# A change to a kernel

A Trainium2 kernel in raw Bass. Each change is traced through the code before it is run; then its result is given, and at the end why.

## The inputs

From the reference program:

~~~python
D_MODEL = 1024
BATCH = 1
SEQ = 512
DEPTH = 1
F32 = jnp.float32
EPS = 1e-6
NEG_INF = -1e30
N_BRANCH = 4
BRANCH_W = D_MODEL // 2
HEAD_DIM = 64
Q_BLOCK = 128
DA_HEADS = BRANCH_W // (2 * HEAD_DIM)
CONV_W = 3
POOL_WINDOWS = (2, 4, 8, 16)
N_POOL = len(POOL_WINDOWS)
POOL_GROUP = BRANCH_W // N_POOL
SW_WINDOW = 128
SW_Q_HEADS = BRANCH_W // HEAD_DIM
SW_KV_HEADS = 2
SW_REP = SW_Q_HEADS // SW_KV_HEADS
PEER_HEADS = 8
PEER_NKEYS = 128
PEER_EXPERTS = PEER_NKEYS * PEER_NKEYS
PEER_DKEY = 256
PEER_TOPK = 16
PEER_CHUNK = 128
COL_SIZES = (
    DA_HEADS * 2 * HEAD_DIM, DA_HEADS * 2 * HEAD_DIM, DA_HEADS * 2 * HEAD_DIM,
    BRANCH_W, BRANCH_W, BRANCH_W,
    BRANCH_W,
    SW_Q_HEADS * HEAD_DIM, SW_KV_HEADS * HEAD_DIM, SW_KV_HEADS * HEAD_DIM,
    N_BRANCH * D_MODEL,
)
IN_COLS = sum(COL_SIZES)
SPLIT_POINTS = tuple(int(v) for v in np.cumsum(COL_SIZES)[:-1])
kernel_name = 'hybrid_gated_parallel_mixers_peer'
_drawn_inputs = setup_inputs
def setup_inputs(seed: int = 0) -> dict:
    key = jax.random.key(seed)
    ks = jax.random.split(key, 24)
    L, D = DEPTH, D_MODEL
    def nrm(k, shape, scale):
        return jax.random.normal(k, shape, F32) * scale
    return {
        'x': nrm(ks[0], (BATCH, SEQ, D), 1.0),
        'c': nrm(ks[1], (BATCH, D), 1.0),
        'w_ada': nrm(ks[2], (L, D, 6 * D), 0.5 * D ** -0.5),
        'b_ada': nrm(ks[3], (L, 6 * D), 0.01),
        'g_norm1': 1.0 + nrm(ks[4], (L, D), 0.02),
        'w_in': nrm(ks[5], (L, D, IN_COLS), D ** -0.5),
        'lam_q1': nrm(ks[6], (L, HEAD_DIM), 0.1),
        'lam_k1': nrm(ks[7], (L, HEAD_DIM), 0.1),
        'lam_q2': nrm(ks[8], (L, HEAD_DIM), 0.1),
        'lam_k2': nrm(ks[9], (L, HEAD_DIM), 0.1),
        'g_subln': 1.0 + nrm(ks[10], (L, 2 * HEAD_DIM), 0.02),
        'conv_w': nrm(ks[11], (L, CONV_W, BRANCH_W), CONV_W ** -0.5),
        'w_pool': nrm(ks[12], (L, N_POOL, POOL_GROUP, POOL_GROUP), POOL_GROUP ** -0.5),
        'pool_scale': 1.0 + nrm(ks[13], (L, BRANCH_W), 0.1),
        'sinks': nrm(ks[14], (L, SW_Q_HEADS), 1.0),
        'w_branch': nrm(ks[15], (L, N_BRANCH, BRANCH_W, D), BRANCH_W ** -0.5),
        'w_o': nrm(ks[16], (L, D, D), D ** -0.5),
        'g_norm2': 1.0 + nrm(ks[17], (L, D), 0.02),
        'w_q': nrm(ks[18], (L, D, PEER_HEADS * PEER_DKEY), D ** -0.5),
        'sub_keys': nrm(ks[19], (L, 2, PEER_NKEYS, PEER_DKEY // 2), (PEER_DKEY // 2) ** -0.5),
        'u_experts': nrm(ks[20], (L, PEER_EXPERTS, D), D ** -0.5),
        'v_experts': nrm(ks[21], (L, PEER_EXPERTS, D), 1.0),
        'g_final': 1.0 + nrm(ks[22], (D,), 0.02),
    }
def setup_inputs(seed=0):
    import zlib
    import numpy as np
    out = dict(_drawn_inputs(seed))
    spreads = {}
    factors = {'g_norm1': 3.394,
     'lam_q1': 64.0,
     'lam_k1': 18.167,
     'lam_q2': 3.318,
     'lam_k2': 200.0,
     'g_subln': 45.376,
     'sinks': 57.88,
     'g_final': 22.689,
     'pool_scale': 7.864,
     'g_norm2': 8.0,
     'w_q': 2.998,
     'sub_keys': 2.97,
     'u_experts': 3.328,
     'v_experts': 2.986}
    for name, (base, spread) in spreads.items():
        noise = np.random.default_rng([zlib.crc32(name.encode()), seed]).standard_normal(out[name].shape)
        drawn = base * np.exp(spread * noise) if base else spread * noise
        out[name] = __import__('jax').numpy.asarray(drawn.astype(out[name].dtype))
    for name, factor in factors.items():
        out[name] = (out[name] * factor).astype(out[name].dtype)
    return out
~~~

## The kernel

This version passes the check below. Parts that the changes do not touch are left out, as marked.

~~~python
from contextlib import ExitStack
import concourse.bass as bass
from concourse import mybir
P = 128
F32 = mybir.dt.float32
F32R = mybir.dt.float32r
BF16 = mybir.dt.bfloat16
U32 = mybir.dt.uint32
ALU = mybir.AluOpType
ACT = mybir.ActivationFunctionType
AX = mybir.AxisListType
EPS = 1e-6
# ... lines 13 to 20 left out
S = 512
# ... lines 22 to 39 left out
FRONT = 16
AHEAD = GATED + FRONT
# ... lines 42 to 48 left out
        self.sem = sem
# ... lines 50 to 478 left out
        sem = {n: k.sem(n) for n in names}
# ... lines 480 to 827 left out
        sem = {n: k.sem(n) for n in names}
# ... lines 829 to 992 left out
        sem = {n: k.sem(n) for n in names}
# ... lines 994 to 1129 left out
        sem = {n: k.sem(n) for n in names}
# ... lines 1131 to 1165 left out
            with act.Fori(1, PH // 2 - 1) as i:
                for j in range(2):
                    split(2 * i + j + 1, 1 - j, i + j)
                    queries(2 * i + j, j)
            split(PH - 1, 1, PH // 2 - 1)
            queries(PH - 2, 0)
            queries(PH - 1, 1)
        @block.vector
        def _(dve):
            def split(b, j):
                dve.wait_ge(sem["hi_ok"], b + 2)
                nc.vector.tensor_tensor(lo[j][:, :, :], raw[j][:, :, :], hi[j][:, :, :].bitcast(F32), ALU.subtract).then_inc(sem["lo_ok"], 1)
            def out(b):
                for m in range(2):
                    dve.wait_ge(sem["sc"], 2 * b + m + 1)
                    nc.vector.tensor_copy(scores[:, :, bass.ds(2 * b + m, 1), :], p_s[m][:, :, :]).then_inc(sem["s_ok"], 1)
            for n, ks in enumerate(halves):
                dve.wait_ge(sem["hi_ok"], n + 1)
                nc.vector.tensor_tensor(lo[0][:, ks, :], raw[0][:, ks, :], hi[0][:, ks, :].bitcast(F32), ALU.subtract).then_inc(sem["lo_ok"], 1)
            split(1, 1)
            def step(ins, cost):
                ranked.inc(ins)
            def fence():
                dve.wait_ge(ranked.sem, ranked.n)
            for b in range(2, PH):
                split(b, b % 2)
                out(b - 2)
                dve.wait_ge(sem["s_ok"], 2 * b - 2)
                rank_keys(nc, scores, top, topi, [(i, 2 * b - 4 + m) for i in range(EARLY_TILES) for m in range(2)], step, fence)
            out(PH - 2)
            out(PH - 1)
        @block.tensor
        def _(pe):
            def product(b, j, first=False):
                if isinstance(b, int) and b == 0:
                    pe.wait_ge(sem["lo_ok"], 1)
                else:
                    pe.wait_ge(sem["lo_ok"], b + 2)
                for m in range(2):
                    if not first:
                        pe.wait_ge(sem["q_ok"], 2 * b + m - 3)
                    ms = slice(m * P, (m + 1) * P)
                    for c in range(KD):
                        if first and j == 0 and (m, c) == (0, KD // 2):
                            pe.wait_ge(sem["lo_ok"], 2)
                        ins = three(nc, acc[2 * j + m][:, :], (hi[j][:, c, ms], lo[j][:, c, ms]),
                                    (keep["h_hi"][:, c, :], keep["h_lo"][:, c, :]), c == 0, c == KD - 1)
                    ins.then_inc(sem["mm"], 1)
            def score(b, first=False):
                for m in range(2):
                    pe.wait_ge(sem["q_ok"], 2 * b + m + 1)
                    if not first:
                        pe.wait_ge(sem["s_ok"], 2 * b + m - 1)
                    for i in range(TT):
                        ins = nc.tensor.matmul(p_s[m][:, i, :], q[m][:, i * P:(i + 1) * P], keys_t[:, m, :], start=True, stop=True)
                    ins.then_inc(sem["sc"], 1)
            product(0, 0, True)
            pe.wait_ge(sem["keys_in"], 16)
            for x in range(2):
                ins = nc.tensor.transpose(p_k[:, x, :], keys[:, x, :], keep["ident"][:, :])
            ins.then_inc(sem["kt"], 1)
            product(1, 1, True)
            pe.wait_ge(sem["kt_ok"], 1)
            score(0, True)
            with pe.Fori(1, PH // 2) as i:
                product(2 * i, 0)
                score(2 * i - 1)
                product(2 * i + 1, 1)
                score(2 * i)
            score(PH - 1)
SOFT_AT = 76
GAP = 3.3
CANDS = 4 * TOPK + 4 * (TOPK - 4)
CH = 32
NT = S - P
DT = NT // P
CHUNKS = NT // CH
GTOK = 8
GT = 4
AT0_AT, V_AT = Y_AT + 24 * KB, X2_AT + 76 * KB
# ... lines 1246 to 1254 stand in the diff
    plain = PLAIN - DOTS_FROM
    if t < PLAIN:
        return EARLY_DOTS * max(0, t + 1 - DOTS_FROM) // plain
    return EARLY_DOTS + (NSLOT - EARLY_DOTS) * (t + 1 - PLAIN) // GATED
def rows_by(t):
    return 0 if t < KNOWN_AT else min(NSLOT, dots_by(t + 1 if t + 1 < PLAIN else t) + RING)
def phase_experts(nc, a, keep, scores, top, topi, acts, gates, turned, raw, u_in, v, at0, v_in, w_in0, rows, few):
    with ExitStack() as stack:
        k = Kit(nc, stack, "u", Y_AT)
        match = [k.sb(f"match{j}", [P, 2, GTOK, P], BF16) for j in range(2)]
        hot = [k.sb(f"hot{j}", [P, 3, GTOK, P], BF16) for j in range(2)]
        assert k.at <= AT0_AT
        k.at = Y_AT + 48 * KB
        ut = [k.sb(f"ut{j}", [P, KD, P]) for j in range(2)]
        hi = [k.sb(f"hi{j}", [P, KD, P], F32R) for j in range(2)]
        lo = [k.sb(f"lo{j}", [P, KD, P], F32R) for j in range(2)]
        ao = [k.sb(f"ao{j}", [P, 2, NT]) for j in range(2)]
        assert k.at <= X2_AT
        k.at = X2_AT + 16 * KB
        gs_at = k.at
        gs = [k.sb(f"gs{j}", [P, P, CH]) for j in range(2)]
        end = k.at
        k.at = gs_at
        cand = k.sb("cand", [P, PH, CANDS])
        chosen = k.sb("chosen", [P, 2, TOPK, P], BF16)
        upto = k.sb("upto", [P, TOPK, P], BF16)
        key_pairs = k.sb("key_pairs", [P, 2, TOPK, PH, 2], BF16)
        best = k.sb("best", [P, PH, TOPK])
        pos = k.sb("pos", [P, PH, TOPK], U32)
        far, far_a, far_b, near_a, near_b = (k.sb(n, [P, PH * TOPK], U32) for n in ("far", "far_a", "far_b", "near_a", "near_b"))
        ranks = k.sb("ranks", [P, 2, PH * TOPK], BF16)
        farf, swap = k.sb("farf", [P, PH * TOPK], BF16), k.sb("swap", [P, 2, PH * TOPK], BF16)
        hf = k.sb("hf", [P, KD, P])
        assert k.at <= end
        k.at = end
        sel = few["sel"]
        k.at = FEW_AT + 2 * KB
        z = k.sb("z", [P, TT * PH])
        keys = k.sb("keys", [P, NT // GTOK, 2, GTOK, 2], BF16)
        rest = [k.sb(f"rest{j}", [P, NT]) for j in range(2)]
        iota = k.sb("iota", [P, P], BF16)
        assert k.at <= TOP_AT
        k.at = TOP_AT
        parts = k.sb("parts", [P, NT // GTOK, 3, GTOK, 2], BF16)
        assert k.at <= V_AT
        p_s = [k.ps(f"s{j}", [P, S]) for j in range(2)]
        p_g = [k.ps(f"g{j}", [P, 4, P]) for j in range(4)]
        p_h = k.ps("h", [P, D])
        names = ("iota_ok ut_ok hi_ok lo_ok mm act_ok a_out0 a_out1 step picked exp_ok sel_ok slot_t slot_ok hot_ok g_mm g_ok "
                 "g_out0 g_out1 hf_ok ht_t ht_ok known dot_ok").split()
        sem = {n: k.sem(n) for n in names}
        row_in = [k.sem(f"row_in{j}") for j in range(RING)]
        dve_c = k.count("dve_chain")
        block = stack.enter_context(nc.Block())
        au = acts.rearrange("(b x) p t -> b p x t", x=2)
        TILES = NE // P
        TURNS = (TILES - PLAIN) // UNROLL
        def at_half(j):
            return raw[j // 2][:, 4 * (j % 2):4 * (j % 2) + 4, :].rearrange("p b (m e) -> p (b m) e", e=P)
        @block.sync
        def _(sp):
            def load(n, j):
                sp.wait_ge(sem["ut_ok"], 2 * n - 2 - FRONT)
                load_experts(sp, a, raw[j], u_in[j], n)
            def store(n, j):
                sp.wait_ge(sem["act_ok"], 2 * n + 2)
                sp.dma_start(au[n], ao[j][:, :, :]).then_inc(sem[f"a_out{j}"], 16)
            def gates_out(c, j):
                sp.wait_ge(sem["g_ok"], (c + 1) * (CH // 4))
                sp.dma_start(gates[c], gs[j][:, :, :]).then_inc(sem[f"g_out{j}"], 16)
            def pair_of(n):
                return GATED // 2 + n
            for n in range(FRONT // 2):
                sp.wait_ge(sem["lo_ok"], 2 * n + 2)
                if n + 2 < FRONT // 2:
                    load_turned(sp, turned, raw[n % 2], u_in[n % 2], pair_of(n + 2))
                else:
                    load_experts(sp, a, raw[n % 2], u_in[n % 2], n + 2)
                store(n, n % 2)
            with sp.Fori(FRONT // 4, PLAIN // 4 - 1) as i:
# ... lines 1335 to 1337 left out
            for j in range(2):
                sp.wait_ge(sem["ut_ok"], PLAIN - FRONT - 2 + 2 * j)
# ... lines 1340 to 1363 left out
        def _(act):
            def split_hi(t, j, wait=True):
                act.wait_ge(sem["ut_ok"], t + 1 - FRONT)
# ... lines 1367 to 1377 left out
                    act.wait_ge(sem[f"a_out{j // 2}"], (t - j) * 4)
                nc.scalar.activation(ao[j // 2][:, j % 2, :], p_s[j % 2][:, 0:NT], ACT.Gelu).then_inc(sem["act_ok"], 1)
            def plain(i, first=False):
                for j in range(4):
                    t = 4 * i + j
                    if isinstance(i, int) and t + 1 < FRONT:
                        split_turned(t + 1, (j + 1) % 4, not (first and j == 0))
                    else:
                        split_hi(t + 1, (j + 1) % 2)
                    gelu(t, j, first)
            split_turned(0, 0, False)
            plain(0, True)
            act.wait_ge(sem["ht_t"], 1)
            for j in range(2):
                nc.scalar.activation(p_h[:, :].rearrange("p (q m r) -> p m q r", q=4, m=KD)[:, 4 * j:4 * j + 4],
                                     p_g[j][:, :, :].rearrange("p m (q r) -> p m q r", q=4), ACT.Copy).then_inc(sem["ht_ok"], 1)
            for i in range(1, FRONT // 4):
                plain(i)
            with act.Fori(FRONT // 4, SOFT_AT // 4) as i:
                plain(i)
            act.wait_ge(sem["picked"], 1)
            nc.scalar.activation(sel[:, 2, :, :], sel[:, 2, :, :], ACT.Exp).then_inc(sem["exp_ok"], 1)
            for t in range(SOFT_AT, PLAIN):
                if t + 1 < PLAIN:
                    split_hi(t + 1, (t + 1) % 2)
                else:
                    split_turned(t + 1, 0)
                gelu(t, t % 4)
            def turn(i, first=False, last=False):
                for x in range(UNROLL):
                    t = PLAIN + i * UNROLL + x
                    if not (last and x == UNROLL - 1):
                        split_turned(t + 1, (x + 1) % 4)
                    chunk = x // 4
                    if x % 4 == 0 and not first:
                        act.wait_ge(sem[f"g_out{chunk}"], 16 * i)
                    for y in range(2):
                        n = 2 * x + y
                        act.wait_ge(sem["g_mm"], 2 * UNROLL * i + n + 1)
                        at = (n % 8) * 4
                        nc.scalar.activation(gs[chunk][:, :, at:at + 4].rearrange("p i t -> p t i"), p_g[n % 4][:, :, :], ACT.Copy).then_inc(sem["g_ok"], 1)
                    gelu(t, x % 4)
            turn(0, True)
            with act.Fori(1, TURNS - 1) as i:
                turn(i)
            turn(TURNS - 1, False, True)
        @block.vector
        def _(dve):
            def dot(n):
                if n == 0:
                    dve.wait_ge(sem["ht_ok"], 2)
                dve.wait_ge(row_in[n % RING], 16 * (n // RING) + 16)
                row = rows[n % RING][:, :]
                nc.vector.tensor_tensor_reduce(out=row, in0=row, in1=p_h[:, :], scale=1.0, scalar=0.0, op0=ALU.mult, op1=ALU.add,
                                               accum_out=few["dots"][:, n:n + 1]).then_inc(sem["dot_ok"], 1)
            def transposes(t):
                for n in range(dots_by(t - 1), dots_by(t)):
                    dot(n)
                if t < FRONT:
                    return
                j = t % 4
                if j % 2 == 0:
                    dve.wait_ge(u_in[j // 2], (t - j) * 16 + 64)
                if t >= FRONT + 2:
                    dve.wait_ge(sem["lo_ok"], t - 1)
                half = raw[j // 2][:, 4 * (j % 2):4 * (j % 2) + 4, :]
                nc.vector.transpose(ut[j % 2][:, :, :].rearrange("p m (b e) -> p b m e", b=4),
                                    half.rearrange("p b (m r) -> p b m r", m=KD)).then_inc(sem["ut_ok"], 1)
            steps = Count(sem["step"])
            tile, spent = [FRONT], [-GAP * PACED]
            def step(ins, cost):
                steps.inc(ins)
                spent[0] += cost
                gap = GAP - DOT_COST * (dots_by(tile[0]) - dots_by(tile[0] - 1))
                if spent[0] >= gap:
                    transposes(tile[0])
                    tile[0] += 1
                    spent[0] -= gap
            def fence():
                dve.wait_ge(steps.sem, steps.n)
# ... lines 1458 to 1463 stand in the diff
            def retrieve(i):
                for s in range(2):
                    rows = both_keys(topi[:, i, :, :])[:, s].rearrange("p h (k o) -> p k h o", o=1)
                    step(nc.vector.tensor_copy(key_pairs[:, s, :, :, :], rows.broadcast_to([P, TOPK, PH, 2])), 0.4)
                half = both_keys(top[:, i, :, :])
                for at, rows, wide in ((0, slice(0, 4), TOPK), (4 * TOPK, slice(4, TOPK), 4)):
                    n = rows.stop - rows.start
                    first = half[:, 0, :, rows].rearrange("p h (k o) -> p h k o", o=1).broadcast_to([P, PH, n, wide])
                    second = half[:, 1, :, 0:wide].rearrange("p h (o k) -> p h o k", o=1).broadcast_to([P, PH, n, wide])
                    step(nc.vector.tensor_tensor(cand[:, :, at:at + n * wide].rearrange("p h (a b) -> p h a b", a=n), first, second, ALU.add), 0.6)
                fence()
                largest(nc, [cand[:, h, :] for h in range(PH)], [best[:, h, :] for h in range(PH)], [pos[:, h, :] for h in range(PH)], step, fence)
                p = pos[:, :, :].rearrange("p h k -> p (h k)")
                small = nc.vector.tensor_scalar
                step(small(far[:, :], p, 6, None, ALU.logical_shift_right), 0.2)
                step(small(near_a[:, :], p, 4, None, ALU.logical_shift_right), 0.2)
                step(small(near_b[:, :], p, 15, None, ALU.bitwise_and), 0.2)
                step(small(far_a[:, :], p, 2, None, ALU.logical_shift_right), 0.2)
                step(small(far_b[:, :], p, 3, None, ALU.bitwise_and), 0.2)
                step(nc.vector.tensor_tensor(sel[:, 2, i, :].rearrange("p (h k) -> p h k", h=PH), best[:, :, :],
                                             best[:, :, 0:1].broadcast_to([P, PH, TOPK]), ALU.subtract), 0.3)
                fence()
                step(nc.vector.tensor_copy(farf[:, :], far[:, :]), 0.2)
                step(nc.vector.tensor_copy(ranks[:, 0, :], near_a[:, :]), 0.2)
                step(nc.vector.tensor_copy(ranks[:, 1, :], near_b[:, :]), 0.2)
                step(small(swap[:, 0, :], far_a[:, :], -12.0, None, ALU.add), 0.2)
                step(nc.vector.tensor_copy(swap[:, 1, :], far_b[:, :]), 0.2)
                fence()
                step(nc.vector.tensor_tensor(swap[:, :, :], swap[:, :, :], ranks[:, :, :], ALU.subtract), 0.2)
                fence()
                step(nc.vector.tensor_tensor(swap[:, :, :], swap[:, :, :], farf[:, :].rearrange("p (s n) -> p s n", s=1).broadcast_to([P, 2, P]), ALU.mult), 0.2)
                fence()
                step(nc.vector.tensor_tensor(ranks[:, :, :], ranks[:, :, :], swap[:, :, :], ALU.add), 0.2)
                fence()
                shape = [P, 2, TOPK, P]
                step(nc.vector.tensor_tensor(chosen[:, :, :, :], ranks[:, :, :].rearrange("p s (a n) -> p s a n", a=1).broadcast_to(shape),
                                             upto[:, :, :].rearrange("p (s a) n -> p s a n", s=1).broadcast_to(shape), ALU.is_equal), 2.2)
                fence()
                for s in range(2):
                    e = chosen[:, s, :, :].rearrange("p a (h y x) -> p (a h) y x", h=PH, x=2)
                    key = key_pairs[:, s, :, :, :].rearrange("p a h (y x) -> p (a h) y x", y=1)
                    step(nc.vector.tensor_tensor(e, e, key.broadcast_to([P, TOPK * PH, TOPK // 2, 2]), ALU.mult), 1.1)
                fence()
                for n in (8, 4, 2):
                    step(nc.vector.tensor_tensor(chosen[:, :, 0:n, :], chosen[:, :, 0:n, :], chosen[:, :, n:2 * n, :], ALU.add), n / 7)
                    fence()
                step(nc.vector.tensor_tensor(sel[:, 0:2, i, :], chosen[:, :, 0, :], chosen[:, :, 1, :], ALU.add), 0.3)
                fence()
            for i in range(EARLY_TILES):
                retrieve(i)
                if i == 0:
                    assert tile[0] <= KNOWN_AT + 1
                    nc.vector.scalar_tensor_tensor(few["idx"][:, :], sel[:, 0, 0, :], float(NK), sel[:, 1, 0, :], ALU.mult, ALU.add).then_inc(sem["known"], 1)
            rank_keys(nc, scores, top, topi, [(i, x) for i in range(EARLY_TILES, TT) for x in range(2 * PH)], step, fence)
            for i in range(EARLY_TILES, TT):
                retrieve(i)
            nc.vector.tensor_copy(z[:, 0:1], sel[:, 2, 0, 0:1]).then_inc(sem["picked"], 1)
            assert tile[0] <= SOFT_AT + 2
            for t in range(tile[0], SOFT_AT + 2):
                transposes(t)
            dve.wait_ge(sem["exp_ok"], 1)
            ev = sel[:, 2, :, :].rearrange("p i (h k) -> p (i h) k", k=TOPK)
            chained(dve, dve_c, nc.vector.reduce_sum(z[:, :], ev, AX.X))
            chained(dve, dve_c, nc.vector.reciprocal(z[:, :], z[:, :]))
            nc.vector.tensor_tensor(ev, ev, z[:, :].rearrange("p (x o) -> p x o", o=1).broadcast_to([P, TT * PH, TOPK]),
                                    ALU.mult).then_inc(sem["sel_ok"], 1)
            for t in range(SOFT_AT + 2, PLAIN):
                transposes(t)
            dve.wait_ge(sem["slot_t"], 3)
            by_slot = [p_g[s][:, 1:, :].rearrange("p i (g t) -> p (i g) t", t=GTOK) for s in range(3)]
            rests = [r[:, :].rearrange("p (g t) -> p g t", t=GTOK) for r in rest]
            def twice(x):
                return x.rearrange("p g (t o) -> p g t o", o=1).broadcast_to([P, NT // GTOK, GTOK, 2])
            for s in range(2):
                nc.vector.tensor_copy(keys[:, :, s, :, :], twice(by_slot[s])).then_inc(sem["slot_ok"], 1)
            chained(dve, dve_c, nc.vector.tensor_copy(parts[:, :, 0, :, :], twice(by_slot[2])))
            chained(dve, dve_c, nc.vector.tensor_tensor(rests[0], by_slot[2], parts[:, :, 0, :, 0], ALU.subtract))
            chained(dve, dve_c, nc.vector.tensor_copy(parts[:, :, 1, :, :], twice(rests[0])))
            chained(dve, dve_c, nc.vector.tensor_tensor(rests[1], rests[0], parts[:, :, 1, :, 0], ALU.subtract))
            nc.vector.tensor_copy(parts[:, :, 2, :, :], twice(rests[1])).then_inc(sem["slot_ok"], 1)
# ... lines 1544 to 1558 left out
        def _(pool):
            nc.gpsimd.iota(upto[:, :, :], pattern=[[1, TOPK], [0, P]], base=0, channel_multiplier=0,
                           allow_small_or_imprecise_dtypes=True).then_inc(sem["iota_ok"], 1)
            nc.gpsimd.iota(iota[:, :], pattern=[[1, P]], base=0, channel_multiplier=0,
                           allow_small_or_imprecise_dtypes=True).then_inc(sem["iota_ok"], 1)
            def split_lo(t, j, wait=True):
# ... lines 1565 to 1567 left out
                nc.gpsimd.tensor_tensor(lo[j][:, :, :], ut[j][:, :, :] if FRONT <= t < PLAIN else at_half(t % 4), hi[j][:, :, :].bitcast(F32), ALU.subtract).then_inc(sem["lo_ok"], 1)
# ... lines 1569 to 1574 left out
            for t in range(2, KNOWN_AT):
                split_lo(t, t % 2)
            pool.wait_ge(sem["known"], 1)
            for t in range(KNOWN_AT, TILES):
# ... lines 1579 to 1662 left out
        sem = {n: k.sem(n) for n in names}
# ... lines 1664 to 1900 left out
~~~

## The check

Each version is built for the chip and then run in the instruction-level simulator with its race detector on. The run must end, and the outputs must be finite and agree with the reference within bounds. A version can fail by a data race, a semaphore race, a deadlock, NaN or inf, wrong values, a read of memory that it has not written, or a refusal by the build. The simulator fills memory that was never written with NaN and refuses most reads of bytes that still belong to an earlier tile.

## Change 1, to the kernel above

~~~diff
--- before.py
+++ after.py
@@ -1246,9 +1246,9 @@
 FEW_AT = X2_AT + 54 * KB
 UNROLL = 8
 RING = 4
-KNOWN_AT = 20
-PACED = FRONT - 6
-DOTS_FROM, EARLY_DOTS = 22, 56
+KNOWN_AT = 17
+PACED = FRONT - 1
+DOTS_FROM, EARLY_DOTS = 18, 60
 DOT_COST = 1.25
 NSLOT = PH * TOPK
 def dots_by(t):
@@ -1458,6 +1458,7 @@
             dve.wait_ge(sem["hi_ok"], 1)
             nc.vector.tensor_tensor(lo[0][:, :, :], at_half(0), hi[0][:, :, :].bitcast(F32), ALU.subtract).then_inc(sem["lo_ok"], 1)
             nc.vector.tensor_tensor(hf[:, :, :], keep["h_hi"][:, :, 0:P].bitcast(F32), keep["h_lo"][:, :, 0:P].bitcast(F32), ALU.add).then_inc(sem["hf_ok"], 1)
+            dve.wait_ge(sem["iota_ok"], 2)
             rank_keys(nc, scores, top, topi, [(i, x) for i in range(EARLY_TILES) for x in range(2 * EARLY_HEADS, 2 * PH)], step, fence)
             def both_keys(x):
                 return x.rearrange("p (h s) k -> p s h k", s=2)
~~~

### Trace

1. The hunks.
 - Hunk 1: `KNOWN_AT` 20→17, which moves the Pool's wait on `known` and the threshold in `rows_by`. `PACED` 10→15, so `spent` starts at -49.5 instead of -33. `DOTS_FROM, EARLY_DOTS` 22, 56→18, 60, which moves dots onto other tiles; this touches `rows`, `row_in`, `dot_ok` and `few["dots"]`.
 - Hunk 2: the Vector engine waits for `iota_ok` ≥ 2 before `rank_keys`.

2. Build assert `tile[0] <= KNOWN_AT + 1`: does it still hold at 18? The passing code had tile ≤ 21 starting from 16, with no dots on tiles 16 to 21 (`dots_by(21)` = 0), so each gap was 3.3. Let C be the cost of all steps up to the end of `retrieve(0)`. Then C - 33 < 6 × 3.3, so C < 52.8. Now C - 49.5 < 3.3, so no transpose has been emitted by then and tile is 16. The assert holds, with no dot before `known`.

3. With tile 16 untransposed at `known`, is there a circle? Pool runs `split_lo` for 2..16. Tile 16 is FRONT, so it reads `ut[0]`, which comes from `transposes(16)`. Activation waits `ut_ok` ≥ 1 for tile 16. Vector reaches `known` through `step` and `fence`, whose waits are on its own `step` semaphore, plus `hi_ok` ≥ 1 and `iota_ok`. None of these needs tile 16. Later `transposes(16)` needs `u_in[0]` ≥ 320, fed by Sync after `lo_ok` values up to 16, all from tiles 0..15. Pool then does tile 16, passes `known` and does 17. `transposes(18)` needs `lo_ok` ≥ 17, which is tile 16, done without `known`. No circle.

4. Which order did the delayed transposes supply? `retrieve` reads `upto` in the `is_equal` step, and `upto` is written by the first Pool `iota`. A `transposes(t)` with t ≥ 18 waits `lo_ok` ≥ 17, which could have ordered that read before. With tile at 16 in `retrieve(0)`, no such wait precedes it, so the question is whether the read races. The added `dve.wait_ge(sem["iota_ok"], 2)` sits before every `retrieve`. Both iotas increment on completion and have no wait ahead of them, so 2 means both landed and cannot block. The Trainium skill's GPSIMD page says completion of a Pool write means the data is in SBUF. Other operands in `retrieve(0)` (`cand`, `pos`, `chosen`, `key_pairs`) are the Vector engine's own, fenced.

5. Dots on plain tiles. PLAIN's value is not printed, but `range(SOFT_AT + 2, PLAIN)` and the 4-tile loops suggest more than 78. Then `dots_by(17)` = 0, `dots_by(18)` = 60//(PLAIN-18) = 0, and at most one dot falls on each tile (60 over at least 60 tiles). Rows: `rows_by(16)` = 0 and `rows_by(17)` = 0 + 4, so the first four gathers belong to Pool's t = 17, just past `known`, in step with `KNOWN_AT`. The first dot comes at t ≥ 19; it needs row 0, issued after `split_lo(17)`, which needs only `transposes(17)`.

6. Middle trip: at Pool t, the last row is `dots_by(t+1)+3`. Its ring slot is freed by dot `dots_by(t+1)-1`, in `transposes(t+1)`. That dot's row is below `dots_by(t)+4` = `rows_by(t-1)`, already issued at t-1. The dots precede the `lo_ok` wait in `transposes`, and `transposes(t)` needs only lo tile t-2. This moves forward. The Pool gather lines are left out, so their exact waits are not judged.

7. The seam and the end: `dots_by(PLAIN-1)` = 60, `rows_by(PLAIN-2)` = `rows_by(PLAIN-1)` = 64. In the gated part, 68 dots are spread where 72 were, so the rate per tile falls. `dots_by` at the last tile is 60 + 68 = 128 = NSLOT when GATED tiles remain. Every dot is still taken once. The gated Vector lines are left out.

8. Assert `tile[0] <= SOFT_AT + 2`: the later start removes 5 × 3.3 = 16.5 of spent cost. The new schedule is about four dots ahead at a given tile, shortening gaps by roughly 4 × 1.25 = 5, or about 1.5 tiles at the full gap of 3.3. Net fewer tiles, so it holds. The remainder is made up by `for t in range(tile[0], SOFT_AT + 2)`.

9. Does that catch-up block at `picked`? Activation needs `ut_ok` through tile 76; Vector signals `picked`, transposes up to 77 and only then waits `exp_ok`. `transposes(77)` needs lo tile 75, whose hi precedes Activation's wait on `picked`. A dot there needs rows from Pool t = 75 at most. It closes.

10. `p_h` before the first dot: `ht_ok` ≥ 2 is still awaited at n == 0. `idx` still goes through `known` before the gathers.

11. Weighing: no fault is found. The riskiest access is the early read of `upto`, closed by the new `iota_ok` wait. What remains is the unseen placement of `rows` and the unseen gated lines. The forecast is that the version passes.

Verdict before the run: it passes the check (chance of passing: 88 in 100).

### Result

The version passed the check. It also gave the right result on a Trainium2 chip.

## Why change 1 passed

A near version failed with a data race:

~~~text
RaceCondition: Single-core race (core 0)
READ(u_upto_6776) without proper synchronization with prior op WRITE(u_upto_6776) which is Pool instruction #105, but this READ is only synchronized with Pool instructions through #104.
Prior Instruction I-8732 :  PL Iota out=[dt.bfloat16@u_upto_6776_set:[[2048, 128], [1, 2048]]] pattern=[[1, 16], [0, 128]] base=0 channel_multiplier=0  update:S[u_iota_ok]++1
[cut]
~~~

From that version to this one:

~~~diff
--- before.py
+++ after.py
@@ -1459,4 +1459,5 @@
             nc.vector.tensor_tensor(lo[0][:, :, :], at_half(0), hi[0][:, :, :].bitcast(F32), ALU.subtract).then_inc(sem["lo_ok"], 1)
             nc.vector.tensor_tensor(hf[:, :, :], keep["h_hi"][:, :, 0:P].bitcast(F32), keep["h_lo"][:, :, 0:P].bitcast(F32), ALU.add).then_inc(sem["hf_ok"], 1)
+            dve.wait_ge(sem["iota_ok"], 2)
             rank_keys(nc, scores, top, topi, [(i, x) for i in range(EARLY_TILES) for x in range(2 * EARLY_HEADS, 2 * PH)], step, fence)
             def both_keys(x):
~~~

The weak place is the `is_equal` step of `retrieve(0)`, which reads `upto`. Pool writes `upto` with its first `iota`.

The new `PACED = FRONT - 1` starts `spent` at -49.5. The old build assert bounds the step costs up to the end of `retrieve(0)` below about 52.8. So likely no `transposes` call comes before that read.

In the starting kernel such a call likely gave the order by accident. `transposes(16)` waits for `u_in[0]` ≥ 320. Sync issues that load only after `lo_ok` ≥ 14, and Pool's share of those counts comes after the `iota` in its stream. `transposes(18)` also waits for `lo_ok` ≥ 17.

The near version lacked only `dve.wait_ge(sem["iota_ok"], 2)`. Its message names the read of `u_upto` against Pool instruction #105, the `Iota`, with the reader synchronized only through #104.

The added wait stands before `rank_keys` and every `retrieve`. Two increments exist, one on each `iota`, so 2 means both are complete, and neither waits for anything in the printed Pool block. The deciding rule is a skill page's: engines are ordered only by semaphores, and an increment attached to a Pool write fires once the data has landed. The message confirms the missing edge, and the chip run gave the right result.

The trace in hindsight. The forecast was right. Step 4 decided it: it found the lost order on `upto` and closed it with the new wait. Step 3 is false in "fed by Sync after `lo_ok` values up to 16, all from tiles 0..15": the load that brings `u_in[0]` to 320 is issued at n = 6, after `lo_ok` ≥ 14, so tiles 0..13. Its finding of no circle stands. Steps 5 to 7 leaned on left-out Pool gather and gated Vector lines. Step 8 leaned on a value of `PLAIN` that is not printed, for its four dots and 1.5 tiles. The pass settles that the build asserts hold and that this schedule neither deadlocks nor races in the simulator.

To carry over. When a pacing constant delays interleaved work on one engine, check which cross-engine waits that work carried, and whether any read now ahead of it, such as one of a Pool-written constant, still has a wait of its own.
